# A change to a kernel

A Trainium2 kernel in raw Bass. Each change is traced through the code before it is run; then its result is given, and at the end why.

## The inputs

From the reference program:

~~~python
D_MODEL = 1024
BATCH = 1
SEQ = 512
DEPTH = 1
DEC_BATCH = 8
DEC_SEQ = 4
PAST_LEN = 256
PAGE_SIZE = 128
GDN_HEADS = 8
GDN_HEAD_DIM = 64
GDN_WIDTH = GDN_HEADS * GDN_HEAD_DIM
CONV_WIDTH = 4
CONV_DIM = 3 * GDN_WIDTH
GDN_CHUNK = 64
FOX_HEADS = 8
FOX_HEAD_DIM = 64
FOX_WIDTH = FOX_HEADS * FOX_HEAD_DIM
Q_BLOCK = 128
N_EXPERTS = 64
N_GROUPS = 8
TOPK_GROUPS = 4
TOP_K = 8
EXPERT_FF = 256
SHARED_FF = 256
ROUTED_SCALE = 2.5
DEEPNORM_ALPHA = (2.0 * DEPTH) ** 0.25
DEEPNORM_BETA = (8.0 * DEPTH) ** -0.25
LN_EPS = 1e-5
RMS_EPS = 1e-6
IN_SIZES = (CONV_DIM, GDN_WIDTH, GDN_HEADS, GDN_HEADS, FOX_WIDTH, FOX_WIDTH, FOX_WIDTH, FOX_HEADS, D_MODEL, D_MODEL)
N_IN = sum(IN_SIZES)
kernel_name = 'hybrid_gdn_fox_moe_deepnorm_adaln_step'
~~~

The reference program's inputs, by name, type and shape:

~~~text
x_prompt: float32 [1, 512, 1024]
x_sample: float32 [8, 4, 1024]
c_prompt: float32 [1, 1024]
c_sample: float32 [8, 1024]
cache_k: float32 [1, 20, 128, 8, 64]
cache_v: float32 [1, 20, 128, 8, 64]
cache_logf: float32 [1, 20, 128, 8]
state_ssm: float32 [1, 8, 8, 64, 64]
state_conv: float32 [1, 8, 3, 1536]
page_table: int32 [8, 2]
w_ada: float32 [1, 1024, 6144]
b_ada: float32 [1, 6144]
w_in: float32 [1, 1024, 5656]
conv_w: float32 [1, 4, 1536]
gdn_a_log: float32 [1, 8]
gdn_dt_bias: float32 [1, 8]
gdn_norm_g: float32 [1, 64]
fox_f_bias: float32 [1, 8]
w_branch_a: float32 [1, 512, 1024]
w_branch_b: float32 [1, 512, 1024]
w_out: float32 [1, 1024, 1024]
ln1_g: float32 [1, 1024]
ln1_b: float32 [1, 1024]
w_router: float32 [1, 1024, 64]
router_bias: float32 [1, 64]
w_gate: float32 [1, 64, 1024, 256]
w_up: float32 [1, 64, 1024, 256]
w_down: float32 [1, 64, 256, 1024]
ws_gate: float32 [1, 1024, 256]
ws_up: float32 [1, 1024, 256]
ws_down: float32 [1, 256, 1024]
ln2_g: float32 [1, 1024]
ln2_b: float32 [1, 1024]
~~~

## The kernel

This version passes the check below. Parts that the changes do not touch are left out, as marked.

~~~python
import numpy as np
import concourse.bass as bass
from concourse import mybir
F32 = mybir.dt.float32
I32 = mybir.dt.int32
U32 = mybir.dt.uint32
ALU = mybir.AluOpType
ACT = mybir.ActivationFunctionType
AX = mybir.AxisListType
P = 128
D = 1024
KD = D // P
# ... lines 13 to 15 left out
PT = SEQ // P
NT = PT + 1
# ... lines 18 to 24 left out
E, GRP, TOPG, TOPK = 64, 8, 4, 8
# ... lines 26 to 34 left out
NRING = 3
COL = dict(qkv=0, z=3 * W, b=4 * W, a=4 * W + H, q=4 * W + 2 * H, k=5 * W + 2 * H, v=6 * W + 2 * H,
           f=7 * W + 2 * H, ga=7 * W + 3 * H, gb=7 * W + 3 * H + D)
OVER = 36
# ... lines 39 to 46 left out
def segments(size, *loads_rows):
    owner = [load for load, rows in loads_rows for _ in range(rows // size)]
    return [(slice(size * i, size * i + size), load) for i, load in enumerate(owner)]
# ... lines 50 to 73 left out
LAST_UNIT = {load: u for u, (_, parts) in enumerate(UNITS) for _, load in parts}
class Tick:
    live = []
    def __init__(self, nc, name):
        self.sem, self.n = nc.alloc_semaphore(name), 0
        Tick.live.append(self)
    def inc(self, ins, by=1):
        ins.then_inc(self.sem, by)
        self.n += by
        return self.n
def chained(eng, tick):
    def run(ins):
        eng.wait_ge(tick.sem, tick.inc(ins))
    return run
def build(nc, A, O):
    Tick.live.clear()
    sb = nc.alloc_sbuf_tensor("arena", [P, 53200], F32)
    bank = [nc.alloc_psum_tensor(f"bank{i}", [P, 512], F32) for i in range(8)]
# ... lines 92 to 107 left out
    def done(tick, ins):
        nc.vector.wait_ge(tick.sem, tick.inc(ins))
# ... lines 110 to 112 left out
    x_tm = at(X0, NT, D)
# ... lines 114 to 124 left out
    ident, causneg, cumU, ones = const(P), const(P), const(P), const(P)
# ... lines 126 to 162 left out
    for i, name in enumerate(("ga", "gb", "ga", "gb")):
# ... lines 164 to 167 left out
    loaded = [Tick(nc, f"stream_loaded{i}") for i in range(NRING)]
# ... lines 169 to 171 left out
    def send_until(sp, n):
        while sent[0] < min(n, len(stream)):
# ... lines 174 to 177 left out
            loaded[i % NRING].inc(sp.dma_start(slot[i % NRING][:, 0:KD * cols].rearrange(
                "p (k n) -> p k n", k=KD), src), 16)
            sent[0] += 1
    def arrived(pe, i):
        pe.wait_ge(loaded[i % NRING].sem, 16 * (i // NRING + 1))
# ... lines 183 to 186 left out
        src, b = LATER[j]
        later_in[b].inc(sp.dma_start(later_slot[b].rearrange("p (k n) -> p k n", k=KD), src), 16)
    def read_by(i, tick):
        last_use[i] = (tick.sem, tick.n)
    vch, ach, gch = Tick(nc, "vector_step"), Tick(nc, "scalar_step"), Tick(nc, "pool_step")
    stored = Tick(nc, "outputs_stored")
    kept += [*loaded, *later_in, *proj_in, vch, ach, gch, stored]
# ... lines 194 to 204 left out
    def modulate(dve, g):
        step = chained(dve, vch)
# ... lines 207 to 210 left out
        by = lambda k0: modT[:, k0 + 4 * g:k0 + 4 * g + 4, 1:DB + 1].unsqueeze(3).to_broadcast([P, 4, DB, DS])
# ... lines 212 to 219 left out
    with nc.Block() as block:
        @block.gpsimd
        def _(pool):
            step = chained(pool, gch)
# ... lines 224 to 229 left out
            fill(ident, (1.0, 0.0), (eq, 0, 1, [[-1, P]]))
# ... lines 231 to 264 left out
        def _(act):
# ... lines 266 to 269 left out
            xload.inc(act.dma_start(x_tm[:, 0:PT, :], A["x_prompt"][0].rearrange("(t p) d -> p t d", p=P)), 16)
            xload.inc(act.dma_start(x_tm[0:NS_TOK, PT, :], A["x_sample"].rearrange("b t d -> (b t) d")), 16)
# ... lines 272 to 285 left out
        def _(pe):
            pe.wait_ge(cload.sem, 32)
            pe.wait_ge(const_done.sem, 1)
            for k in range(KD):
                mm = nc.tensor.transpose(bank[4][:, k * 9:k * 9 + 9], call[:, k * P:(k + 1) * P], ident[0:DB + 1, 0:DB + 1])
# ... lines 291 to 303 left out
            for t in range(NT):
                n = TOKS[t]
                for half in range(2):
# ... lines 307 to 309 left out
                    for k in range(4):
                        kk = 4 * half + k
                        mm = nc.tensor.transpose(bank[4 + j % 4][:, k * n:(k + 1) * n], x_tm[0:n, t, kk * P:(kk + 1) * P], ident[0:n, 0:n])
# ... lines 313 to 326 left out
        def _(dve):
            step = chained(dve, vch)
# ... lines 329 to 351 left out
            dve.wait_ge(gch.sem, gch.n)
# ... lines 353 to 376 left out
    def token_major(out, t, lhs, w, cols, kt=KD):
# ... lines 378 to 381 left out
    def keep_warm(out, n):
        for _ in range(n):
            nc.tensor.matmul(out, ident, ident, start=True, stop=True)
    with nc.Block() as block:
        @block.tensor
        def _(pe):
# ... lines 388 to 411 left out
            def gates(t):
                pe.wait_ge(fk_sb.sem, CW)
                sm_mm.inc(token_major(bank[7][0:TOKS[t], 24 * t:24 * t + 24], t, hT, w24, slice(0, 24)))
            def key_rows(t):
                pe.wait_ge(fv_sb.sem, t + 1)
                n = TOKS[t]
                for cc in range(CW):
                    mm = nc.tensor.transpose(bank[t][0:n, cc * P:(cc + 1) * P], fk[:, cc, t * P:t * P + n], ident)
# ... lines 420 to 428 left out
            gates(0)
            values(1)
            gates(1)
            gates(2)
            values(2)
            gates(3)
            gates(4)
# ... lines 436 to 451 left out
        def _(act):
            step = chained(act, ach)
            for m in range(CW):
                act.wait_ge(fq_mm.sem, m + 1)
                step(nc.scalar.mul(fq[:, m, 0:HALF], bank[2 * m][:, 0:HALF], SCALE))
                fq_sb.inc(nc.scalar.mul(fq[:, m, HALF:TOK], bank[2 * m + 1][:, 0:HALF], SCALE))
# ... lines 458 to 466 left out
            step(nc.scalar.activation(spt[:, 1], spt[:, 0], ACT.Exp, scale=-1.0))
            step(nc.scalar.activation(nega, nega, ACT.Exp))
            gate_l.inc(nc.scalar.activation(spt[:, 0, :, 0:H], sm[:, :, 0:H], ACT.Exp, scale=-1.0))
# ... lines 470 to 474 left out
            step(nc.scalar.mul(nF[:, 0:SEQ], bank[5][0:H, :], -1.0))
            step(nc.scalar.mul(nF_odd[:, 0:SEQ], bank[5][0:H, :], -1.0))
            nF_sb.inc(nc.scalar.mul(nF[:, SEQ:TOK], bank[6][0:H, 0:NS_TOK], -1.0))
        @block.vector
        def _(dve):
            step = chained(dve, vch)
# ... lines 481 to 539 left out
    def filled(eng, group):
        b, n = group_at[group]
        eng.wait_ge(bank_filled[b].sem, n)
# ... lines 543 to 545 left out
    def was_read(eng, group):
        b, n = group_at[group]
        eng.wait_ge(bank_read[b].sem, n)
# ... lines 549 to 576 left out
    def conv_rows(pe, m, ring):
        pe.wait_ge(conv_act.sem, m + 1)
        out = open_bank(pe, ("rows", m), ring)
        for t in range(PT):
            mm = nc.tensor.transpose(out[:, t * P:(t + 1) * P], post[m % 2][:, t * P:(t + 1) * P], ident)
        close_bank(("rows", m), mm)
    def sample_rows(pe, i, ring):
        pe.wait_ge(conv_act.sem, 4 * i + 4)
        out = open_bank(pe, ("sample rows", i), ring)
        for j in range(4):
            mm = nc.tensor.transpose(out[0:NS_TOK, j * P:(j + 1) * P], post_s[:, 4 * i + j, :], ident)
        close_bank(("sample rows", i), mm)
    def conv_in(act, m, half):
        run, seqs = windows(pre[m % 2])
        src = filled(act, ("in", m, half))
# ... lines 592 to 596 left out
        step = chained(act, ach)
# ... lines 598 to 610 left out
    def conv_gate(dve, m):
        step = chained(dve, vch)
# ... lines 613 to 615 left out
    def conv_part(dve, m, i):
        step = chained(dve, vch)
# ... lines 618 to 635 left out
        src = filled(dve, ("rows", m))
        read(("rows", m), nc.vector.tensor_copy(qkv_tm[:, 0:PT, m * P:(m + 1) * P], src.ap().rearrange("p (t n) -> p t n", t=PT)))
        was_read(dve, ("rows", m))
    def load_pages(sp, b):
        for g in range(NPG):
            page = sp.value_load(A["page_table"][b:b + 1, g:g + 1], min_val=0, max_val=NPHYS - 1)
            for i, name in enumerate(("cache_k", "cache_v")):
                kv_load[b % NKV].inc(sp.dma_start(KV[b % NKV][:, NPG * i + g, :].unsqueeze(1), A[name][0, bass.ds(page, 1)].rearrange(
                    "a p h d -> p a (h d)")), 16)
    RING, SB = (5, 6), (bank[0], bank[1], bank[7])
    with nc.Block() as block:
        @block.tensor
        def _(pe):
# ... lines 649 to 659 left out
            def out_transposes(t):
                pe.wait_ge(o_norm.sem, t + 1)
                out = open_bank(pe, ("oT", t), RING)
                for cc in range(CW):
                    mm = nc.tensor.transpose(out[:, cc * P:(cc + 1) * P], o_rows[:, cc * P:(cc + 1) * P], ident)
                close_bank(("oT", t), mm)
            def prob_transposes(j):
# ... lines 667 to 669 left out
                for s in range(JOBS[j][0] + 1):
                    mm = nc.tensor.transpose(bank[2 + j % 2][:, s * P:(s + 1) * P], prob[j % 2][:, s, :], ident)
# ... lines 672 to 676 left out
            for m in range(CT):
                mm = nc.tensor.transpose(out[:, m * n:(m + 1) * n], hist[:, m * P:(m + 1) * P], ident[0:n, 0:n])
# ... lines 679 to 681 left out
            for j, (t, h) in enumerate(JOBS):
# ... lines 683 to 703 left out
        def _(sp):
# ... lines 705 to 716 left out
            for b in range(DB):
                for g in range(NPG):
                    page = sp.value_load(A["page_table"][b:b + 1, g:g + 1], min_val=0, max_val=NPHYS - 1)
# ... lines 720 to 724 left out
        def _(dve):
            step = chained(dve, vch)
# ... lines 727 to 735 left out
            def maxima(j):
                t = JOBS[j][0]
                dve.wait_ge(s_mm.sem, j + 1)
                diag = SB[j % len(SB)][:, t * P:(t + 1) * P]
                step(nc.vector.tensor_tensor(diag, diag, causneg, ALU.add))
                s_max.inc(nc.vector.tensor_reduce(nm[:, j:j + 1], SB[j % len(SB)][:, 0:P * (t + 1)], AX.X, ALU.max, negate=True))
            CONV_AT = {5: (0,), 6: (1, 2), 7: (3,)}
            for j, (t, h) in enumerate(JOBS):
# ... lines 744 to 757 left out
        def _(act):
# ... lines 759 to 774 left out
            hist_half.inc(nc.scalar.mul(taps, taps, 0.5))
            for j, (t, h) in enumerate(JOBS):
# ... lines 777 to 793 left out
        def _(pool):
            step = chained(pool, gch)
# ... lines 796 to 820 left out
    with nc.Block() as block:
        @block.tensor
        def _(pe):
# ... lines 824 to 834 left out
            def score(b):
# ... lines 836 to 838 left out
                for cc in range(CW):
                    for g in range(NPG):
                        at_ = 256 * (cc % 2) + P * g
                        mm = nc.tensor.transpose(bank[cc // 2][:, at_:at_ + P], KV[b % NKV][:, g, cc * P:(cc + 1) * P], ident)
# ... lines 843 to 867 left out
            def value(b):
# ... lines 869 to 871 left out
                for g in range(NPG):
                    nc.tensor.transpose(bank[5][:, P * g:P * g + P], ps_[b % 2][:, P * g:P * g + P], ident)
                sp_mm.inc(nc.tensor.transpose(bank[5][0:NS_TOK, 256:384], ps_[b % 2][:, 256:288], ident))
# ... lines 875 to 940 left out
        def _(dve):
            step = chained(dve, vch)
# ... lines 943 to 1013 left out
    for quarter in range(4):
        g = [("gate", quarter, i // 4, i // 2 % 2, i % 2) for i in range(16)]
        a, b = [("raw", 2 * quarter + i) for i in range(2)], [("rows", 2 * quarter + i) for i in range(2)]
        PIECES += g[0:4] + a[0:1] + g[4:8] + b[0:1] + g[8:10] + a[1:2] + g[10:14] + b[1:2] + g[14:16]
    GROUPS = [p for p in PIECES if p[0] != "gate" or p[4] == 1]
    GROUP_OF = {p: i for i, p in enumerate(GROUPS)}
    ends, next_piece = {}, [0]
    slab_end = [None] * len(LATER)
    def later_piece(pe, p):
        kind = p[0]
        if kind == "gate":
# ... lines 1025 to 1030 left out
        if (kind != "gate" or part == 0) and n >= 2:
# ... lines 1032 to 1054 left out
    def later_pieces(pe, place, count):
        for p in PIECES[next_piece[0]:next_piece[0] + count]:
            later_piece(pe, p)
        next_piece[0] += count
        ends[place] = sum(q[0] != "gate" or q[4] == 1 for q in PIECES[0:next_piece[0]])
# ... lines 1060 to 1086 left out
    with nc.Block() as block:
        @block.tensor
        def _(pe):
# ... lines 1090 to 1100 left out
            for m in range(CT):
                mm = nc.tensor.transpose(bank[3 + m // 4][0:n, (m % 4) * P:(m % 4 + 1) * P], cnew[:, m, :], ident)
# ... lines 1103 to 1106 left out
        def _(dve):
            step = chained(dve, vch)
# ... lines 1109 to 1126 left out
        def _(act):
            step = chained(act, ach)
# ... lines 1129 to 1193 left out
    with nc.Block() as block:
        @block.tensor
        def _(pe):
# ... lines 1197 to 1199 left out
            def keys_and_decays(t):
# ... lines 1201 to 1203 left out
                for i, s in enumerate(srcs):
                    if t and i == 2:
                        pe.wait_ge(u_sb.sem, 4 * t)
                    for cc in range(CW):
                        mm = nc.tensor.transpose(bank[i][:, cc * P:(cc + 1) * P], s[:, cc * P:(cc + 1) * P], ident)
# ... lines 1209 to 1224 left out
                if t == 0:
                    later_pieces(pe, "first inverse", 10)
            def levels(t):
# ... lines 1228 to 1232 left out
                for hb in range(2):
                    for h in heads(hb):
                        for c in CHUNKS:
                            mm = nc.tensor.matmul(bank[hb][c, col(h)], Um[c, h, :], ident[c, c], start=True, stop=True)
# ... lines 1237 to 1261 left out
            def weighted_rows(t):
# ... lines 1263 to 1269 left out
                for h in range(H):
                    for ch, c in enumerate(CHUNKS):
# ... lines 1272 to 1307 left out
        def _(dve):
            step = chained(dve, vch)
# ... lines 1310 to 1404 left out
        def _(act):
            def keys_and_decays(t):
# ... lines 1407 to 1431 left out
                if t == 0:
                    scales_to_psum(1)
                    later_out(act, "first inverse")
# ... lines 1435 to 1448 left out
            for t in range(PT):
# ... lines 1450 to 1461 left out
                for ch, c in enumerate(CHUNKS):
                    w2_sb.inc(nc.scalar.mul(nw2T[:, :, c], bank[W2_BANK[ch]][:, 0:256].rearrange("p (c n) -> p c n", c=CW), -1.0))
                for place in ((t, "w"), (t, "state", 0), (t, "state between"), (t, "state", 1)):
                    later_out(act, place)
            for tick in (mod_out, *gate_out):
                act.wait_ge(tick.sem, tick.n)
# ... lines 1468 to 1520 left out
        def _(pool):
            step = chained(pool, gch)
# ... lines 1523 to 1545 left out
            TT, TS = nc.gpsimd.tensor_tensor, nc.gpsimd.tensor_scalar
            def sum_keys(out):
                n = HD // 2
                while n >= 1:
                    dst = stmp[:, 0:n, :] if n > 1 else out.unsqueeze(1)
                    step(TT(dst, stmp[:, 0:n, :], stmp[:, n:2 * n, :], ALU.add))
                    n //= 2
            for t in range(DS):
                kt, qt = sx[:, t, 1, :], sx[:, t, 0, :]
                step(TT(stmp, sS, over_v(kt), ALU.mult))
                sum_keys(skv)
                step(TS(skv, skv, snab[:, t:t + 1], None, ALU.mult))
                step(TT(skv, skv, sv[:, t, :], ALU.add))
                step(TS(skv, skv, sab[:, t, 0:1], None, ALU.mult))
                step(TT(stmp, over_v(kt), skv.unsqueeze(1).to_broadcast([P, HD, 32]), ALU.mult))
                step(TS(sS, sS, sab[:, t, 1:2], None, ALU.mult))
                step(TT(sS, sS, stmp, ALU.add))
                step(TT(stmp, sS, over_v(qt), ALU.mult))
# ... lines 1564 to 1583 left out
    on = [at(T2 + 1700 + 512 * i, W) for i in range(2)]
    ro_sum, ro_root, on_done, onT_mm, onT_sb = (Tick(nc, n) for n in (
        "out_squares_summed", "out_norms_rooted", "gated_out_done", "gated_outT_in_psum", "gated_outT_copied"))
    with nc.Block() as block:
        @block.vector
        def _(dve):
            step = chained(dve, vch)
# ... lines 1591 to 1606 left out
        def _(pe):
            for t in range(NT):
# ... lines 1609 to 1616 left out
                for cc in range(CW):
                    mm = nc.tensor.transpose(bank[t % 2][:, cc * n:(cc + 1) * n], on[t % 2][0:n, cc * P:(cc + 1) * P], ident[0:n, 0:n])
# ... lines 1619 to 1629 left out
        def _(sp):
            branch_in[0].inc(sp.dma_start(wba, A["w_branch_a"][0].rearrange("(k p) n -> p k n", p=P)), 16)
            x_back.inc(sp.dma_start(x_tm[:, 0:PT, :], A["x_prompt"][0].rearrange("(t p) d -> p t d", p=P)), 16)
            x_back.inc(sp.dma_start(x_tm[0:NS_TOK, PT, :], A["x_sample"].rearrange("b t d -> (b t) d")), 16)
# ... lines 1634 to 1648 left out
    gates = scratch(NT, 8)
# ... lines 1650 to 1661 left out
    m1s, m2s, ent = scratch(OVER, p=E), scratch(OVER, p=E), scratch(2, p=E)
# ... lines 1663 to 1665 left out
    tab_f, tab_i, count_i = scratch(2, p=OVER), scratch(2, p=OVER, dt=I32), scratch(1, p=E, dt=I32)
# ... lines 1667 to 1672 left out
    over_d = nc.dram_tensor("overflow_table", (OVER, 2), I32).ap()
    count_d = nc.dram_tensor("overflow_count", (1, 1), I32).ap()
    fill_done, side_store, r_load, m_load = (Tick(nc, n) for n in ("fillers_done", "fillers_stored", "router_loaded", "mod_rows_loaded"))
    tokval_made, mod_ready = Tick(nc, "token_values_made"), Tick(nc, "mod_rows_ready")
    def load_mod(eng, dst, i, tick):
        cols = slice(D * i, D * i + D)
        tick.inc(eng.dma_start(dst[:, 0, :], mod_d[0:1, cols].broadcast_to([P, D])), 16)
        for t in range(DS):
            tick.inc(eng.dma_start(dst[t:NS_TOK:DS, 1, :], mod_d[1:DB + 1, cols]), 16)
# ... lines 1682 to 1687 left out
    with nc.Block() as block:
        @block.tensor
        def _(pe):
            pe.wait_ge(branch_in[0].sem, 16)
            for m in range(KD):
                for w, tick, free, rhs, b0 in ((wba, ya_mm, ta_done, oTa, 0), (wbb, yb_mm, tb_done, oTb, 4)):
# ... lines 1694 to 1698 left out
                    tick.inc(feature_major(w, m, rhs, bank[b:b + 2], CW))
        @block.gpsimd
        def _(pool):
            step = chained(pool, gch)
# ... lines 1703 to 1728 left out
        def _(act):
            step = chained(act, ach)
# ... lines 1731 to 1742 left out
        def _(dve):
            step = chained(dve, vch)
# ... lines 1745 to 1757 left out
            def sample_token_values():
                dve.wait_ge(gch.sem, gch.n)
# ... lines 1760 to 1762 left out
            for m in range(KD - 1):
                dve.wait_ge(sg_done.sem, m + 1)
                for i, (y, out, b0, tick) in enumerate(((ya_mm, ta, 0, ta_done), (yb_mm, tb, 4, tb_done))):
# ... lines 1766 to 1769 left out
                    done(tick, nc.vector.tensor_tensor(out[:, HALF:TOK], bank[b + 1][:, 0:HALF], g[:, HALF:TOK], ALU.mult))
# ... lines 1771 to 1776 left out
    gt2b = at(X0 + 9472, 2, D)
# ... lines 1778 to 1788 left out
    b_gt, b_gt2, gt_ready = at(T2 + 4352, D), at(T2 + 6400, D), Tick(nc, "gate_rows_ready")
# ... lines 1790 to 1800 left out
    def load_expert(sp, n, e, gu, dn):
        both = gate_up_slot(n)
        for name, dst, tick in (("w_gate", both[:, 0], gu), ("w_up", both[:, 1], gu), ("w_down", down_slot(n), dn)):
# ... lines 1804 to 1808 left out
            sp.dma_start(dst, src.rearrange("(p k) n -> p k n", p=P)).then_inc(tick.sem, 16)
    def load_by_rank(sp, n):
        e = sp.value_load(order_d[LOADS[n]:LOADS[n] + 1, :], min_val=0, max_val=E - 1)
# ... lines 1812 to 1824 left out
    Yb = [at(X0 + 13568, D), at(X0 + 14592, D), at(WS0, D), at(WS0 + D, D)]
    hid = [at(WS0 + 2 * D + FF * i, FF) for i in range(2)]
    hidT = [at(WS0 + 2 * D + 512 + FF * i, 2, P) for i in range(2)]
    lng2, lnb2 = at(WS0 + 3 * D, D), at(WS0 + 4 * D, D)
    ov_f, ov_floor = at(T2 + 4 * NU, 1), at(T2 + 4 * NU + 1, 1)
# ... lines 1830 to 1836 stand in the diff
    diag = [at(d0 + 512 + P * i, P) for i in range(2 * NPE)]
    st2 = [at(d0 + 512 + 2 * P * NPE + 16 * i, 16) for i in range(2)]
    TAIL = [PT, 0, 1, 2, 3]
    rows_s = at(T2 + 2 * D, 2, D)
    assert T2 + 4 * D <= WS0 + 3 * D
# ... lines 1842 to 1848 left out
    su_mm, s_silu, s_hid, sT_mm, sT_sb, sd_mm, s_fold, gates_done = (Tick(nc, n) for n in (
# ... lines 1850 to 1858 left out
    l2_load, all_rows = Tick(nc, "ln2_loaded"), Tick(nc, "all_rows_written")
    ov_w, ov_l, ov_g, ov_out, ov_turn, pool_turn = (Tick(nc, n) for n in (
        "late_weights", "late_rows", "late_tokens", "late_scattered", "late_turn", "late_pool_turn"))
    ov_c1, ov_c2, ov_c3, ov_c4, ov_idx = (Tick(nc, n) for n in ("late_floor", "late_rounded_up", "late_rounded", "late_from", "late_rows_ready"))
    ov_xt, ov_xa, ov_xv, ov_gu, ov_s, ov_h, ov_ht, ov_hs, ov_d, ov_ya, ov_yv = (Tick(nc, n) for n in (
# ... lines 1864 to 1870 stand in the diff
        return nc.gpsimd.indirect_dma_start(out=into, out_offset=None, in_=h2_d, in_offset=bass.IndirectOffsetOnAxis(ap=rows, axis=0),
                                            bounds_check=TOK - 1, oob_is_err=False)
    def scatter_rows(rows, of):
        return nc.gpsimd.indirect_dma_start(out=y_d, out_offset=bass.IndirectOffsetOnAxis(ap=rows, axis=0), in_=of, in_offset=None,
                                            bounds_check=TOK * TOPK - 1, oob_is_err=False)
    def transpose_rows(half, of):
        for k in range(4):
            kk = 4 * half + k
            mm = nc.tensor.transpose(bank[half][:, k * P:(k + 1) * P], of[:, kk * P:(kk + 1) * P], ident)
# ... lines 1880 to 1884 left out
                                      start=k == 0, stop=k == KD - 1)
        return mm
    def down_half(out, half, h, parts):
        for k in range(2):
            for rows, n in parts:
# ... lines 1890 to 1898 stand in the diff
                    unit(i)
            eng.sem_inc(after_late[name].sem, 1)
        eng.sem_inc(after_late[name].sem, 1)
    with nc.Block() as block:
        @block.sync
        def _(sp):
# ... lines 1905 to 1923 left out
            for n in range(4, E):
                load_by_rank(sp, n)
            def late(i):
                e = sp.value_load(over_d[bass.ds(i, 1), 0:1], min_val=0, max_val=E - 1)
                row = sp.value_load(over_d[bass.ds(i, 1), 1:2], min_val=0, max_val=E * LC - P)
# ... lines 1929 to 1935 stand in the diff
                if t == PT:
                    src = y_d[SEQ * TOPK:TOK * TOPK, :].rearrange("(i q c) d -> q i (c d)", q=4, c=2)
                    for q in range(4):
# ... lines 1939 to 1946 stand in the diff
                stored.inc(sp.dma_start(out, x_tm[0:TOKS[t], t, :]), 16)
            sp.wait_ge(stored.sem, stored.n)
        @block.tensor
        def _(pe):
            def out_rows(t, *halves):
# ... lines 1952 to 1960 left out
            def h2_transposes(t):
                n = TOKS[t]
                pe.wait_ge(h2_done.sem, t + 1)
                for half in range(2):
                    if t:
                        pe.wait_ge(h2T_sb.sem, 2 * (t - 1) + half + 1)
                    for k in range(4):
                        kk = 4 * half + k
                        mm = nc.tensor.transpose(bank[2 + half][:, k * n:(k + 1) * n], h2[0:n, kk * P:(kk + 1) * P], ident[0:n, 0:n])
# ... lines 1970 to 2003 left out
            def down(t):
# ... lines 2005 to 2010 left out
                for k in range(2):
                    mm = nc.tensor.transpose(bank[4][:, k * n:(k + 1) * n], shS[t][0:n].rearrange("p (f k) -> p k f", k=2)[:, k, :], ident[0:n, 0:n])
# ... lines 2013 to 2020 left out
                else:
                    pe.wait_ge(s_fold.sem, 1)
# ... lines 2023 to 2037 left out
            def table():
                pe.wait_ge(row_done.sem, 1)
                tab_mm.inc(nc.tensor.matmul(bank[7][0:OVER, 268:270], m1s, ent, start=True, stop=True))
            def unit_rows():
                pe.wait_ge(dup_done.sem, 1)
                nc.tensor.transpose(bank[5][:, 0:E], ranked[:, 0:P], ident[0:E, 0:E])
                nc.tensor.transpose(bank[5][:, E:2 * E], twice.rearrange("p a n -> p (a n)"), ident[0:E, 0:E])
                nc.tensor.transpose(bank[5][:, 2 * E:3 * E], ranked[:, P:2 * P], ident[0:E, 0:E])
                unit_mm.inc(nc.tensor.transpose(bank[5][:, 3 * E:4 * E], quad.rearrange("p a n -> p (a n)"), ident[0:E, 0:E]))
# ... lines 2047 to 2089 left out
            def shared_step(kind, t):
                n = TOKS[t]
                if kind == "hiddenT":
                    pe.wait_ge(s_fold.sem, t)
                    for k in range(2):
                        mm = nc.tensor.transpose(bank[7][:, k * n:(k + 1) * n], shS[t][0:n].rearrange("p (f k) -> p k f", k=2)[:, k, :], ident[0:n, 0:n])
# ... lines 2096 to 2105 left out
            def xT(u):
                pe.wait_ge(g_ld[u % RX].sem, 16 * (u // RX + 1))
                for half, free in enumerate((xt_a, xt_v)):
# ... lines 2109 to 2120 left out
            def hiddenT(u):
# ... lines 2122 to 2124 left out
                for k in range(2):
                    mm = nc.tensor.transpose(bank[4][:, k * P:(k + 1) * P], hid[u % 2].rearrange("p (f k) -> p k f", k=2)[:, k, :], ident)
                mm.then_inc(at_mm.sem, 1)
            def down_of(u):
# ... lines 2129 to 2132 left out
                for half, free in enumerate((y_a, y_v)):
# ... lines 2134 to 2139 left out
            pe.wait_ge(s_fold.sem, 3)
# ... lines 2141 to 2156 left out
            def late(i):
# ... lines 2158 to 2164 left out
                pe.wait_ge(ov_h.sem, i + 1)
                for k in range(2):
                    mm = nc.tensor.transpose(bank[4][:, k * P:(k + 1) * P], hid[0].rearrange("p (f k) -> p k f", k=2)[:, k, :], ident)
                mm.then_inc(ov_ht.sem, 1)
                pe.wait_ge(ov_hs.sem, i + 1)
# ... lines 2170 to 2176 stand in the diff
                if t == PT:
                    pe.wait_ge(y_ld[t][0].sem, 64)
                    for c in range(2):
                        for half in range(2):
                            mm = nc.tensor.matmul(bank[half][0:n, :], diag[c][:, 0:n], rows_s[:, c, 512 * half:512 * half + 512],
                                                  start=c == 0, stop=c == 1)
                    sum_mm.inc(mm)
# ... lines 2184 to 2195 stand in the diff
            load_mod(act, gtb, 0, gtb_load)
            act.wait_ge(mT_last.sem, 1)
            gtb_load.inc(act.dma_start(b_gt, A["b_ada"][0:1, 2 * D:3 * D].broadcast_to([P, D])), 16)
            ln_load.inc(act.dma_start(lng, A["ln1_g"].broadcast_to([P, D])), 16)
            ln_load.inc(act.dma_start(lnb, A["ln1_b"].broadcast_to([P, D])), 16)
            load_mod(act, gt2b, 3, gt2_load)
# ... lines 2202 to 2230 left out
            def store_table():
                act.wait_ge(tab_done.sem, 2)
                tab_out.inc(act.dma_start(over_d, tab_i), 16)
                tab_out.inc(act.dma_start(count_d, count_i[0:1]), 16)
# ... lines 2235 to 2274 left out
            for u in range(NU):
# ... lines 2276 to 2284 left out
                if u == 4:
                    act.wait_ge(s_fold.sem, NT)
                    l2_load.inc(act.dma_start(lng2, A["ln2_g"].broadcast_to([P, D])), 16)
                    l2_load.inc(act.dma_start(lnb2, A["ln2_b"].broadcast_to([P, D])), 16)
            y_low(NU - 1)
            def late(i):
                act.wait_ge(ov_xt.sem, i + 1)
                nc.scalar.copy(XT[0][:, 0:4, :], bank[0].ap().rearrange("p (k n) -> p k n", k=4)).then_inc(ov_xa.sem, 1)
                act.wait_ge(ov_gu.sem, i + 1)
# ... lines 2294 to 2300 stand in the diff
                if TAIL[i] == PT:
                    for c in range(2):
                        for q in range(4):
                            rows = slice(QUAD * q, QUAD * q + QUAD)
# ... lines 2305 to 2311 stand in the diff
                root2.inc(nc.scalar.activation(v, v, ACT.Sqrt))
            act.wait_ge(all_rows.sem, 1)
            act.wait_ge(gates_done.sem, 1)
# ... lines 2315 to 2320 stand in the diff
        @block.gpsimd
        def _(pool):
            def enter(t, k):
                scat.inc(nc.gpsimd.indirect_dma_start(out=list_rows, out_offset=bass.IndirectOffsetOnAxis(ap=adi[:, t, k:k + 1], axis=0),
                                                      in_=tokval[:, t, k:k + 1], in_offset=None), 16)
# ... lines 2326 to 2348 left out
            for u in range(RX - 1):
                gather(u)
            for u in range(NU):
                if u + RX - 1 < NU:
                    gather(u + RX - 1)
# ... lines 2354 to 2359 stand in the diff
                pool.wait_ge(ov_idx.sem, i + 1)
                pool.sem_inc(pool_turn.sem, 1)
                gather_rows(Xg[0], ov_from).then_inc(ov_g.sem, 16)
                pool.wait_ge(ov_ya.sem, i + 1)
                pool.wait_ge(ov_yv.sem, i + 1)
                pool.sem_inc(pool_turn.sem, 1)
                scatter_rows(ov_to, Yb[0]).then_inc(ov_out.sem, 16)
# ... lines 2367 to 2374 stand in the diff
            TT, TS, STT = nc.vector.tensor_tensor, nc.vector.tensor_scalar, nc.vector.scalar_tensor_tensor
            def add_gate_bias(load, gate, bias):
                dve.wait_ge(load.sem, 16 * (DS + 2))
                for i, m in enumerate((P, NS_TOK)):
                    done(gt_ready, TT(gate[0:m, i], gate[0:m, i], bias[0:m], ALU.add))
            def layernorm(t):
                n = TOKS[t]
                r, x = res[0:n], x_tm[0:n, t, :]
# ... lines 2383 to 2385 left out
                for half in range(2):
                    dve.wait_ge(wo_mm.sem, 2 * t + half + 1)
                    for rows, part in TWO if t == PT else [(slice(0, P), slice(0, 512))]:
                        cols = slice(512 * half + part.start, 512 * half + part.stop)
                        ins = TT(r[:, cols], bank[half][rows, 0:part.stop - part.start], gtb[0:n, t // PT, cols], ALU.mult)
                        vch.inc(ins) if part.stop < 512 else done(wo_read, ins)
                step(STT(r, x, ALPHA, r, ALU.mult, ALU.add))
# ... lines 2393 to 2404 left out
                step(TT(out, by_k(x), by_k(mod_g[0:n, t // PT]), ALU.mult))
                done(h2_done, TT(out, out, by_k(mod_b[0:n, t // PT]), ALU.add))
            def residual(t):
                n = TOKS[t]
                x = x_tm[0:n, t, :]
                if t == 0:
                    dve.wait_ge(ln_load.sem, 32)
                step(TT(x, x, lng[0:n], ALU.mult))
                done(x1_done, TT(x, x, lnb[0:n], ALU.add))
            def choose(t):
# ... lines 2415 to 2418 left out
                step(TT(sbias[:, t, :], sig[:, t, :], rb, ALU.add))
# ... lines 2420 to 2422 left out
                step(TT(gsc[:, t, :], m8[:, t, :, 0], m8[:, t, :, 1], ALU.add))
                other, own = gsc[:, t, :].unsqueeze(1).to_broadcast([P, 8, 8]), gsc[:, t, :].unsqueeze(2).to_broadcast([P, 8, 8])
                step(TT(eqm[:, t], other, own, ALU.is_equal))
                step(TT(eqm[:, t], eqm[:, t], ltg, ALU.mult))
                step(TT(gt8[:, t], other, own, ALU.is_gt))
                step(TT(eqm[:, t], eqm[:, t], gt8[:, t], ALU.add))
# ... lines 2429 to 2432 left out
                step(TT(g8(msk), g8(sbias), rank8[:, t, :].unsqueeze(2).to_broadcast([P, 8, 8]), ALU.add))
# ... lines 2434 to 2436 left out
            def address(t):
# ... lines 2438 to 2440 left out
                step(TT(key[:, t, :], got[:, 0:E], before_, ALU.add))
                step(TT(key[:, t, :], key[:, t, :], selm[:, t, :], ALU.mult))
# ... lines 2443 to 2450 left out
                done(pos_rd, TT(base, got[:, E:2 * E], before_, ALU.add))
            def shared_hidden(t):
# ... lines 2453 to 2456 left out
                s_hid.inc(TT(h, h, up, ALU.mult))
            def shared_fold(t):
                n = TOKS[t]
                dve.wait_ge(sd_mm.sem, t + 1)
                for half in range(2):
                    cols = slice(512 * half, 512 * half + 512)
                    x = x_tm[0:n, t, cols]
                    step(TT(shD[0:n], bank[DOWN_BANKS[t][half]][0:n, :], gt2b[0:n, t // PT, cols], ALU.mult))
                    ins = STT(x, x, ALPHA, shD[0:n], ALU.mult, ALU.add)
                    done(s_fold, ins) if half else step(ins)
            def totals():
                done(tot_done, TT(base, base, ebase, ALU.subtract))
            def rank_experts():
                ids, e = iotaE[0:E], iotap[0:E]
                step(STT(keyf, base[0:E], float(E), ids, ALU.mult, ALU.subtract))
                dve.wait_ge(cnt_mm.sem, 1)
                count = bank[7][0:E, 256:257]
                step(STT(keyp, count, float(E), e, ALU.mult, ALU.subtract))
                step(nc.vector.tensor_copy(nsort[:, 1:2], count))
# ... lines 2476 to 2479 left out
            def order_and_excess():
# ... lines 2481 to 2485 left out
                step(TT(excess, by_rank[:, 1:2], caps, ALU.subtract))
                step(TS(over, excess, 0.0, None, ALU.is_gt))
                for m in range(1, TOK // P):
                    ins = STT(over, excess, float(P * m), over, ALU.is_gt, ALU.add)
                    done(over_done, ins) if m == TOK // P - 1 else step(ins)
            def overflow_rows():
                dve.wait_ge(cum_mm.sem, 1)
                ids = iotaE[0:E, 0:OVER]
                step(nc.vector.tensor_copy(sums, bank[7][0:E, 264:266]))
                step(TS(m2s, ids, sums[:, 0:1], None, ALU.is_ge))
                step(TT(sums[:, 0:1], sums[:, 0:1], over, ALU.subtract))
                step(TS(m1s, ids, sums[:, 0:1], None, ALU.is_ge))
                step(TT(m1s, m1s, m2s, ALU.subtract))
                step(nc.vector.tensor_copy(ent[:, 0:1], by_rank[:, 0:1]))
                step(STT(ent[:, 1:2], by_rank[:, 0:1], float(LC), caps, ALU.mult, ALU.add))
                done(row_done, STT(ent[:, 1:2], sums[:, 0:1], -float(P), ent[:, 1:2], ALU.mult, ALU.add))
                done(tab_done, nc.vector.tensor_copy(count_i, sums[:, 1:2]))
            def overflow_table():
                dve.wait_ge(tab_mm.sem, 1)
                step(nc.vector.tensor_copy(tab_f, bank[7][0:OVER, 268:270]))
                step(STT(tab_f[:, 1:2], iotap[0:OVER], float(P), tab_f[:, 1:2], ALU.mult, ALU.add))
                done(tab_done, nc.vector.tensor_copy(tab_i, tab_f))
            def gate_sums():
                step(TT(scr5, sig, selm, ALU.mult))
# ... lines 2510 to 2516 left out
            def gate_values(t):
                for k in range(TOPK):
                    step(STT(junk, iotaE, idxf[:, t, k:k + 1], sig[:, t, :], ALU.is_equal, ALU.mult, accum_out=sk[:, t, k:k + 1]))
                ins = TS(gates[:, t, :], sk[:, t, :], wsum[:, t:t + 1], None, ALU.mult)
# ... lines 2521 to 2535 left out
            for out, b, g in ((ta, 2, sg[(KD - 1) % NG][:, 0, :]), (tb, 6, sg[(KD - 1) % NG][:, 1, :])):
                step(TT(out[:, 0:HALF], bank[b][:, 0:HALF], g[:, 0:HALF], ALU.mult))
                step(TT(out[:, HALF:TOK], bank[b + 1][:, 0:HALF], g[:, HALF:TOK], ALU.mult))
            done(mT_last, TT(mT[:, KD - 1, :], ta, tb, ALU.add))
# ... lines 2540 to 2543 left out
            add_gate_bias(gt2_load, gt2b, b_gt2)
# ... lines 2545 to 2572 left out
            def fold_beside(kind, t):
# ... lines 2574 to 2578 left out
                x = x_tm[0:n, t, cols]
                step(TT(shD[0:n], bank[7][0:n, :], gt2b[0:n, t // PT, cols], ALU.mult))
                ins = STT(x, x, ALPHA, shD[0:n], ALU.mult, ALU.add)
                done(s_fold, ins) if half else done(s_low, ins)
# ... lines 2583 to 2622 left out
            def late(i):
# ... lines 2624 to 2633 left out
                dve.wait_ge(ov_xt.sem, i + 1)
                nc.vector.tensor_copy(XT[0][:, 4:8, :], bank[1].ap().rearrange("p (k n) -> p k n", k=4)).then_inc(ov_xv.sem, 1)
                dve.wait_ge(ov_s.sem, i + 1)
                nc.vector.tensor_tensor(hid[0], hid[0], bank[2][:, FF:2 * FF], ALU.mult).then_inc(ov_h.sem, 1)
                dve.wait_ge(ov_ht.sem, i + 1)
# ... lines 2639 to 2665 stand in the diff
                done(var2, TS(st[:, 13:14], st[:, 13:14], LN_EPS, None, ALU.add))
                dve.wait_ge(root2.sem, i + 1)
                step(nc.vector.reciprocal(st[:, 13:14], st[:, 13:14]))
                step(STT(a, a, st[:, 12:13], lng2[0:n], ALU.subtract, ALU.mult))
                done(y_done, STT(x_tm[0:n, t, :], a, st[:, 13:14], lnb2[0:n], ALU.mult, ALU.add))
# ... lines 2671 to 2692 left out
~~~

## The check

Each version is built for the chip and then run in the instruction-level simulator with its race detector on. The run must end, and the outputs must be finite and agree with the reference within bounds. A version can fail by a data race, a semaphore race, a deadlock, NaN or inf, wrong values, a read of memory that it has not written, or a refusal by the build. The simulator fills memory that was never written with NaN and refuses most reads of bytes that still belong to an earlier tile.

## Change 1, to the kernel above

~~~diff
--- before.py
+++ after.py
@@ -1830,7 +1830,7 @@
     ov_to, ov_from = at(T2 + 4 * NU + 2, 1, dt=U32), at(T2 + 4 * NU + 3, 1, dt=U32)
     SHARED_BESIDE = {0: (("hiddenT", 3), ("low", 3)), 1: (("high", 3), ("hiddenT", 4)), 2: (("low", 4), ("high", 4))}
     sd_low, s_low = Tick(nc, "shared_down_low"), Tick(nc, "shared_folded_low")
-    NPE = 6
+    NPE, FIRST = 5, 2
     halves = lambda off: (at(off, 4, D), at(off + 4 * D, 4, D))
     rows8 = [halves(8 * D * i) for i in range(3)] + [(at(X0 + 5120, 4, D), at(X0 + 11520, 4, D))]
     acc = [at(T2, D), at(T2 + D, D)]
@@ -1864,7 +1864,9 @@
         "late_xT_in_psum", "late_xT_low", "late_xT_high", "late_gate_up", "late_silu", "late_hidden", "late_hiddenT_in_psum",
         "late_hiddenT", "late_down", "late_y_low", "late_y_high"))
     after_late = {n: Tick(nc, f"late_units_passed_{n}") for n in ("sp", "pe", "act", "dve", "pool")}
-    y_ld = [[Tick(nc, f"expert_rows_loaded{t}_{h}") for h in range(2)] for t in range(NT)]
+    y_ld = [[Tick(nc, f"expert_rows_loaded{t}_{h}") for h in range((4 if t == TAIL[-1] else 2) if t < PT else 1)] for t in range(NT)]
+    first_scaled = Tick(nc, "first_row_scaled")
+    scaled, based = Tick(nc, "second_row_scaled"), Tick(nc, "first_rows_on_residual")
     diag_done, sum_mm, sum_rd, var2, root2, y_done = (Tick(nc, n) for n in (
         "gate_diagonals", "rows_summed", "sum_read", "variance2_done", "deviation2_done", "y_done"))
     def gather_rows(into, rows):
@@ -1890,9 +1892,12 @@
                 mm = nc.tensor.matmul(out[rows, :], h[:, k, rows], down_slot(n)[:, k, 512 * half:512 * half + 512], start=k == 0, stop=k == 1)
         return mm
     one = [(slice(0, P), 0)]
-    def late_units(eng, name, unit):
+    def loaded(t, k):
+        return y_ld[t][k * len(y_ld[t]) // 8].sem
+    def late_count(eng):
         eng.wait_ge(tab_out.sem, 32)
-        n = eng.value_load(count_d, min_val=0, max_val=OVER)
+        return eng.value_load(count_d, min_val=0, max_val=OVER)
+    def late_units(eng, name, unit, n):
         with eng.If(n > 0):
             with eng.Fori(0, OVER) as i:
                 with eng.If(n > i):
@@ -1929,7 +1934,7 @@
                 sp.wait_ge(ov_turn.sem, i + 1)
                 load_expert(sp, 0, e, ov_w, ov_w)
                 sp.dma_start(ov_f, list_rows[bass.ds(row, P), :]).then_inc(ov_l.sem, 16)
-            late_units(sp, "sp", late)
+            late_units(sp, "sp", late, late_count(sp))
             sp.wait_ge(all_rows.sem, 1)
             for t in TAIL:
                 n = TOKS[t]
@@ -1939,8 +1944,10 @@
                         y_ld[t][0].inc(sp.dma_start(rows_s[QUAD * q:QUAD * q + QUAD].rearrange("p c d -> p (c d)"), src[q]), 16)
                     continue
                 src = y_d[P * t * TOPK:(P * t + n) * TOPK, :].rearrange("(p k) d -> p k d", k=TOPK)
-                for h in range(2):
-                    y_ld[t][h].inc(sp.dma_start(rows8[t][h][0:n], src[:, 4 * h:4 * h + 4, :]), 16)
+                width = 8 // len(y_ld[t])
+                for piece, tick in enumerate(y_ld[t]):
+                    k = width * piece
+                    tick.inc(sp.dma_start(rows8[t][k // 4][0:n, k % 4:k % 4 + width, :], src[:, k:k + width, :]), 16)
             for i, t in enumerate(TAIL):
                 sp.wait_ge(y_done.sem, i + 1)
                 out = A["y_prompt"][0, P * t:P * t + P, :] if t < PT else A["y_sample"].rearrange("b t d -> (b t) d")
@@ -2170,7 +2177,7 @@
                 for half in range(2):
                     mm = down_half(bank[5 + half], half, hidT[0], one)
                 mm.then_inc(ov_d.sem, 1)
-            late_units(pe, "pe", late)
+            late_units(pe, "pe", late, late_count(pe))
             for i, t in enumerate(TAIL):
                 n = TOKS[t]
                 pe.wait_ge(diag_done.sem, 8 + NPE * i)
@@ -2184,12 +2191,12 @@
                     continue
                 if i >= 2:
                     pe.wait_ge(sum_rd.sem, i - 1)
-                for k in range(NPE):
-                    if k % 4 == 0:
-                        pe.wait_ge(y_ld[t][k // 4].sem, 16)
+                for k in range(FIRST, FIRST + NPE):
+                    if k % 2 == 0:
+                        pe.wait_ge(loaded(t, k), 16)
                     for half in range(2):
-                        mm = nc.tensor.matmul(bank[2 * (i % 2) + half][0:n, :], diag[NPE * (i % 2) + k][0:n, 0:n],
-                                              rows8[t][k // 4][0:n, k % 4, 512 * half:512 * half + 512], start=k == 0, stop=k == NPE - 1)
+                        mm = nc.tensor.matmul(bank[2 * (i % 2) + half][0:n, :], diag[NPE * (i % 2) + k - FIRST][0:n, 0:n],
+                                              rows8[t][k // 4][0:n, k % 4, 512 * half:512 * half + 512], start=k == FIRST, stop=k == FIRST + NPE - 1)
                 sum_mm.inc(mm)
         @block.scalar
         def _(act):
@@ -2294,7 +2301,7 @@
                 nc.scalar.activation(hid[0], bank[2][:, 0:FF], ACT.Silu).then_inc(ov_s.sem, 1)
                 act.wait_ge(ov_d.sem, i + 1)
                 nc.scalar.copy(Yb[0][:, 0:512], bank[5][:, :]).then_inc(ov_ya.sem, 1)
-            late_units(act, "act", late)
+            late_units(act, "act", late, late_count(act))
             def diagonals(i):
                 if i >= 2:
                     act.wait_ge(sum_mm.sem, i - 1)
@@ -2305,7 +2312,12 @@
                             diag_done.inc(nc.scalar.mul(diag[c][rows, 0:QUAD], ident[rows, rows], gates[rows, PT, 2 * q + c:2 * q + c + 1]))
                     return
                 for k in range(NPE):
-                    diag_done.inc(nc.scalar.mul(diag[NPE * (i % 2) + k], ident, gates[:, TAIL[i], k:k + 1]))
+                    diag_done.inc(nc.scalar.mul(diag[NPE * (i % 2) + k], ident, gates[:, TAIL[i], FIRST + k:FIRST + k + 1]))
+            def scale(i):
+                t = TAIL[i]
+                act.wait_ge(loaded(t, 1), 16)
+                nc.scalar.mul(rows8[t][0][:, 0, :], rows8[t][0][:, 0, :], gates[:, t, 0:1]).then_inc(first_scaled.sem, 1)
+                scaled.inc(nc.scalar.mul(rows8[t][0][:, 1, :], rows8[t][0][:, 1, :], gates[:, t, 1:2]))
             def root(i):
                 act.wait_ge(var2.sem, i + 1)
                 v = st2[i % 2][0:TOKS[TAIL[i]], 13:14]
@@ -2315,6 +2327,8 @@
             diagonals(0)
             diagonals(1)
             for i in range(NT):
+                if i + 1 < NT:
+                    scale(i + 1)
                 root(i)
                 if i + 2 < NT:
                     diagonals(i + 2)
@@ -2354,6 +2368,7 @@
                 if u:
                     scatter(u - 1)
             scatter(NU - 1)
+            count = late_count(pool)
             for j in range(RY):
                 pool.wait_ge(y_out[j].sem, 16 * len(range(j, NU, RY)))
             def late(i):
@@ -2367,8 +2382,19 @@
                 pool.wait_ge(ov_out.sem, i * 16 + 16)
                 pool.sem_inc(ov_turn.sem, 1)
             pool.sem_inc(ov_turn.sem, 1)
-            late_units(pool, "pool", late)
+            late_units(pool, "pool", late, count)
             pool.sem_inc(all_rows.sem, 1)
+            pool.wait_ge(gt_ready.sem, 4)
+            pool.wait_ge(s_fold.sem, NT)
+            step = chained(pool, gch)
+            for i, t in enumerate(TAIL):
+                if t < PT:
+                    pool.wait_ge(first_scaled.sem, i)
+                    pool.wait_ge(scaled.sem, i)
+                    first, second = rows8[t][0][:, 0, :], rows8[t][0][:, 1, :]
+                    step(nc.gpsimd.tensor_tensor(first, first, second, ALU.add))
+                    step(nc.gpsimd.tensor_tensor(first, first, gt2b[:, 0, :], ALU.mult))
+                    based.inc(nc.gpsimd.tensor_tensor(first, first, x_tm[:, t, :], ALU.add))
         @block.vector
         def _(dve):
             step = chained(dve, vch)
@@ -2639,27 +2665,26 @@
                 nc.vector.tensor_copy(hidT[0], bank[4][:, 0:2 * P].rearrange("p (k n) -> p k n", k=2)).then_inc(ov_hs.sem, 1)
                 dve.wait_ge(ov_d.sem, i + 1)
                 nc.vector.tensor_copy(Yb[0][:, 512:D], bank[6][:, :]).then_inc(ov_yv.sem, 1)
-            late_units(dve, "dve", late)
+            late_units(dve, "dve", late, late_count(dve))
             dve.wait_ge(l2_load.sem, 32)
             for i, t in enumerate(TAIL):
                 n = TOKS[t]
                 a, st = acc[i % 2][0:n], st2[i % 2][0:n]
-                gate = lambda k: gates[0:n, t, k:k + 1]
                 dve.wait_ge(sum_mm.sem, i + 1)
                 if t < PT:
-                    dve.wait_ge(y_ld[t][1].sem, 16)
+                    dve.wait_ge(loaded(t, 7), 16)
                 for half in range(2):
                     cols = slice(512 * half, 512 * half + 512)
                     if t == PT:
                         ins = TT(a[:, cols], bank[2 * (i % 2) + half][0:n, :], gt2b[0:n, 1, cols], ALU.mult)
                         done(sum_rd, ins) if half else step(ins)
                         continue
-                    ins = STT(a[:, cols], rows8[t][1][0:n, 3, cols], gate(7), bank[2 * (i % 2) + half][0:n, :], ALU.mult, ALU.add)
+                    ins = STT(a[:, cols], rows8[t][1][0:n, 3, cols], gates[0:n, t, 7:8], bank[2 * (i % 2) + half][0:n, :], ALU.mult, ALU.add)
                     done(sum_rd, ins) if half else step(ins)
                 if t < PT:
-                    step(STT(a, rows8[t][1][0:n, 2, :], gate(6), a, ALU.mult, ALU.add))
                     step(TT(a, a, gt2b[0:n, 0, :], ALU.mult))
-                step(TT(a, a, x_tm[0:n, t, :], ALU.add))
+                    dve.wait_ge(based.sem, i)
+                step(TT(a, a, rows8[t][0][:, 0, :] if t < PT else x_tm[0:n, t, :], ALU.add))
                 for j in range(2):
                     step(nc.vector.bn_stats(st[:, 6 * j:6 * j + 6], a[:, 512 * j:512 * j + 512]))
                 step(nc.vector.bn_aggr(st[:, 12:14], st[:, 0:12]))
~~~

### Trace

1. The hunks in order.
   - `NPE` goes from 6 to 5 and `FIRST = 2` is new, so `diag` and `st2` addresses change.
   - `y_ld` becomes lists of 2, 2, 2, 4 and 1 ticks. `first_scaled`, `scaled` and `based` are added.
   - `loaded` is new, and `late_units` is split into `late_count` plus a body.
   - The SP loads run in pieces.
   - PE sums rows k = 2..6.
   - ACT `diagonals` shifts its gate index, and `scale(i)` is added.
   - Pool reads the count earlier and gains a tail loop on `rows8[t][0][:, 0, :]`.
   - DVE drops row 6 and adds the Pool result in place of `x_tm`.

2. Arithmetic of the sum. PE covers k = 2,3,4,5,6 with diagonal `gates[..., FIRST + k]`, k = 0..4, which are gates 2..6. DVE adds row 7 with gate 7. ACT multiplies rows 0 and 1 by gates 0 and 1, and Pool adds them. Each of the eight rows is counted once. DVE multiplies rows 2..7 by `gt2b`. Pool multiplies rows 0 and 1 by `gt2b[:, 0, :]` and adds `x_tm`. The total is x + gt2b * (all rows), the old value up to fp32 order. For t == PT, DVE still adds `x_tm[0:n, t, :]`.

3. Load pieces. `TAIL = [PT, 0, 1, 2, 3]` with PT = 4, so `TAIL[-1]` is 3 and is defined ahead of `y_ld`.
   - For t = 0, width is 4: k = 0 goes to half 0, columns 0:4, and k = 4 to half 1, 0:4.
   - For t = 3, width is 2: k = 0, 2, 4, 6 go to half 0 at 0:2 and 2:4, then half 1 at 0:2 and 2:4.
   - `loaded(t, k)` with two ticks gives index k*2//8: 0 for k < 4, else 1. With four ticks it gives k//2.
   - PE waits at k = 2, 4, 6. For t = 3 these are ticks 1, 2, 3, exactly the pieces with rows 2..6. DVE's `loaded(t, 7)` is the last tick and ACT's `loaded(t, 1)` the first.

   Each tick carries one DMA and is waited to 16, the full count which the Trainium skill (DMA page) says means all data landed. The PT case uses only `y_ld[t][0]`, at 64 after four DMAs.

4. PE and diagonals. `diag` has 10 tiles. i = 0 uses `diag[0]` and `diag[1]` with 8 increments; i = 1 uses 5..9, i = 2 uses 0..4, i = 4 uses 0..4. PE waits `8 + NPE * i`: 8, 13, 18, 23, 28, matching 8 + 5 per tile. Reuse is guarded by `act.wait_ge(sum_mm.sem, i - 1)`. Start falls at k = 2 and stop at k = 6, so each bank group opens and closes once. Banks 2*(i%2)+half are reused after `sum_rd` i-1, as before.

5. Does moving `st2` down by 256 words meet an older use? The new place starts at d0 + 512 + 1280, inside the old `diag` range. DVE first writes `st2` after `sum_mm` 1, which follows `diag_done` 8, and ACT makes those after `all_rows` and `gates_done`. The range is therefore as free for DVE as it was for ACT.

6. ACT `scale`. i = 0 runs `scale(1)` (t = 0), i = 1 `scale(2)`, i = 3 `scale(4)` (t = 3), i = 4 none. Each raises `first_scaled` and `scaled` by 1, so both hold i after `scale(i)`. Pool waits both at i, for i = 1..4; each semaphore has one producer in order. The two muls write different rows, and each completion is observed. PE reads only rows 2 and 3 of that half, so its reads and the in-place writes share no bytes. The operands are SBUF fp32 with a [P,1] scale, which ScalarE takes.

7. Pool tail. The three tensor_tensor operations form a chain on `first`: the first two go through `step`, which waits on `gch` after each, and the third raises `based`. The Trainium skill's GPSIMD page warns that consecutive Pool instructions are no barrier; the waits answer that. All operands are SBUF.
   - `x_tm`: Pool waits `s_fold` at NT = 5. `shared_fold` and the "high" fold each add one per tile, and ACT's own `act.wait_ge(s_fold.sem, NT)` shows that five are reached.
   - `gt2b`: `gt_ready` reaches 4 when `add_gate_bias` has run for both gates, two increments each. The gt2b call is printed; the gtb call is left out, though layernorm reads `gtb` and `b_gt` is loaded for it.
   - A later write to `x_tm[0:n, t, :]` is DVE's `y_done` instruction for the same t, which follows `dve.wait_ge(based.sem, i)`.

8. `based` count. Pool skips i = 0 (t = PT), then raises it to 1..4 for i = 1..4. DVE waits i only under `if t < PT`. The values agree on every trip: i = 1 needs 1, i = 4 needs 4. DVE then reads `rows8[t][0][:, 0, :]` after Pool's last write.

9. Can the queues wait in a circle? ACT at i = 0 waits on tile 0's load, which SP issues without a wait after `all_rows`. `root(0)` needs DVE i = 0, which needs PE on diagonals already built. `root(1)` needs `based` 1, which needs `scale(1)`, already issued. At i = 3 ACT runs `scale(4)` ahead of `root(3)`; DVE i = 4 needs `based` 4 and `diagonals(4)`, issued at ACT's i = 2. Pool's tail follows its own `all_rows` increment. No circle appears.

10. Early `late_count(pool)`. It waits `tab_out` at 32, the sum of ACT's two stores in `store_table`, and then reads `count_d`. That store depends on `tab_done`, not on the `y_out` waits that now follow. The `y_out` waits remain ahead of the late units and of the `all_rows` increment, so the y rows stay ordered. The other engines evaluate the count at the same place as before.

11. `gch` increments. The new steps raise `gch.n` while the Pool body is emitted, before the DVE body of that block. A DVE wait on `gch.n` there would pick up the new total, but the printed DVE lines of that block have none; the rest is left out. Net new semaphores are 4 (three ticks plus one in `y_ld`); the total cannot be formed from the printed lines.

12. Weighing. No data race, count error or circle was found. The riskiest new access is Pool's read-modify-write of `rows8[t][0][:, 0, :]` between ACT's scaling and DVE's add. It is closed by the waits on `first_scaled` and `scaled`, and by `dve.wait_ge(based.sem, i)`. What remains is the semaphore total and the left-out `gt_ready` call. The forecast is a pass.

Verdict before the run: it passes the check (chance of passing: 87 in 100).

### Result

The version passed the check.

## Why change 1 passed

A near version failed with a semaphore race:

~~~text
SemaphoreRace: Activation (I-11957) waits for semaphore $231 expert_rows_loaded0_0 >= 16, which can be met by SP (I-8602) (incremented it to 16) and also by SP (I-8603) (incremented it to 32): on hardware the wait may pass after either.
~~~

From that version to this one:

~~~diff
--- before.py
+++ after.py
@@ -1865,5 +1865,5 @@
         "late_hiddenT", "late_down", "late_y_low", "late_y_high"))
     after_late = {n: Tick(nc, f"late_units_passed_{n}") for n in ("sp", "pe", "act", "dve", "pool")}
-    y_ld = [[Tick(nc, f"expert_rows_loaded{t}_{h}") for h in range(2)] for t in range(NT)]
+    y_ld = [[Tick(nc, f"expert_rows_loaded{t}_{h}") for h in range((4 if t == TAIL[-1] else 2) if t < PT else 1)] for t in range(NT)]
     first_scaled = Tick(nc, "first_row_scaled")
     scaled, based = Tick(nc, "second_row_scaled"), Tick(nc, "first_rows_on_residual")
@@ -1893,4 +1893,6 @@
         return mm
     one = [(slice(0, P), 0)]
+    def loaded(t, k):
+        return y_ld[t][k * len(y_ld[t]) // 8].sem
     def late_count(eng):
         eng.wait_ge(tab_out.sem, 32)
@@ -1943,7 +1945,8 @@
                     continue
                 src = y_d[P * t * TOPK:(P * t + n) * TOPK, :].rearrange("(p k) d -> p k d", k=TOPK)
-                for h in range(2):
-                    for a in (0, 2):
-                        y_ld[t][h].inc(sp.dma_start(rows8[t][h][0:n, a:a + 2, :], src[:, 4 * h + a:4 * h + a + 2, :]), 16)
+                width = 8 // len(y_ld[t])
+                for piece, tick in enumerate(y_ld[t]):
+                    k = width * piece
+                    tick.inc(sp.dma_start(rows8[t][k // 4][0:n, k % 4:k % 4 + width, :], src[:, k:k + width, :]), 16)
             for i, t in enumerate(TAIL):
                 sp.wait_ge(y_done.sem, i + 1)
@@ -2191,5 +2194,5 @@
                 for k in range(FIRST, FIRST + NPE):
                     if k % 2 == 0:
-                        pe.wait_ge(y_ld[t][k // 4].sem, 32 if k % 4 else 16)
+                        pe.wait_ge(loaded(t, k), 16)
                     for half in range(2):
                         mm = nc.tensor.matmul(bank[2 * (i % 2) + half][0:n, :], diag[NPE * (i % 2) + k - FIRST][0:n, 0:n],
@@ -2313,5 +2316,5 @@
             def scale(i):
                 t = TAIL[i]
-                act.wait_ge(y_ld[t][0].sem, 16)
+                act.wait_ge(loaded(t, 1), 16)
                 nc.scalar.mul(rows8[t][0][:, 0, :], rows8[t][0][:, 0, :], gates[:, t, 0:1]).then_inc(first_scaled.sem, 1)
                 scaled.inc(nc.scalar.mul(rows8[t][0][:, 1, :], rows8[t][0][:, 1, :], gates[:, t, 1:2]))
@@ -2670,5 +2673,5 @@
                 dve.wait_ge(sum_mm.sem, i + 1)
                 if t < PT:
-                    dve.wait_ge(y_ld[t][1].sem, 32)
+                    dve.wait_ge(loaded(t, 7), 16)
                 for half in range(2):
                     cols = slice(512 * half, 512 * half + 512)
~~~

The place that could most easily have broken is the wait on a partly loaded tile. ACT's `scale(i)` needs only rows 0 and 1, and PE starts at row 2, while later rows of the same tile may still be in flight.

In the near version each half was loaded by two DMAs on one tick (`for a in (0, 2)`), and ACT waited `act.wait_ge(y_ld[t][0].sem, 16)`. SP issues both without a wait between them. The message names the pair: I-8602, which took `expert_rows_loaded0_0` to 16, and I-8603, which took it to 32. Either may satisfy the wait.

That is also a chip hazard by the Trainium skill's DMA page: two DMAs in flight that share a semaphore let one's early engine completions fill the other's count, so 16 need not mean that rows 0 and 1 have landed.

This version gives each piece its own tick, `for piece, tick in enumerate(y_ld[t])`, and each reader waits for 16 through `loaded(t, k)`, the full count of one DMA. For t = 3 the index is k * 4 // 8, that is k // 2: row 1 uses tick 0, rows 2, 4 and 6 use ticks 1, 2 and 3, and row 7 uses tick 3. For t = 0 to 2, rows 0 to 3 use tick 0 and rows 4 to 7 use tick 1.

The trace in hindsight. The forecast was right. Step 3 decided it: one DMA per tick, waited to 16, is what the near version lacked. Step 1 is false in saying that `diag` addresses change: `diag[i]` stays at `d0 + 512 + P * i`, the list only shrinks from 12 tiles to 10, and `st2` alone moves. Step 4 is true in what it lists but leaves out i = 3, which uses 5..9 by `NPE * (i % 2)`. Its waits hold: 8, 13, 18, 23, 28. Step 12 names Pool's read-modify-write as the riskiest access; the near version broke in the loads instead, at the wait that step 3 had closed. Step 11 and the `gtb` half of step 7's `gt_ready` count rested on left-out lines; the simulator pass settles the build, the semaphore total and that wait being met.

To carry over. When a load is split into pieces so that a reader can start early, check that no wait leaves uncounted a piece on its semaphore that may be in flight together with the pieces it counts, and that the index used by each reader picks the piece holding its rows.
